# A change to a kernel

A Trainium2 kernel in raw Bass. Each change is traced through the code before it is run; then its result is given, and at the end why.

## The inputs

From the reference program:

~~~python
D_MODEL = 1024
BATCH = 1
SEQ = 256
DEPTH = 2
CTX_LEN = 256
GRID_W = 64
HEAD_DIM = 64
AXIS_DIM = HEAD_DIM // 2
ATTN_WIDTH = D_MODEL // 2
N_Q_HEADS = ATTN_WIDTH // HEAD_DIM
N_KV_HEADS = N_Q_HEADS // 4
KV_WIDTH = N_KV_HEADS * HEAD_DIM
FOURIER_WIDTH = D_MODEL // 4
FOURIER_GROUP = 64
N_FOURIER_GROUPS = FOURIER_WIDTH // FOURIER_GROUP
GMLP_WIDTH = D_MODEL // 4
GMLP_HEAD = 64
N_GMLP_HEADS = GMLP_WIDTH // GMLP_HEAD
CHUNK = 128
Q_BLOCK = 128
MIX_WIDTH = ATTN_WIDTH + FOURIER_WIDTH + GMLP_WIDTH
IN_WIDTH = ATTN_WIDTH + 2 * KV_WIDTH + FOURIER_WIDTH + 2 * GMLP_WIDTH
SPLITS = [ATTN_WIDTH, ATTN_WIDTH + KV_WIDTH, ATTN_WIDTH + 2 * KV_WIDTH,
          ATTN_WIDTH + 2 * KV_WIDTH + FOURIER_WIDTH,
          ATTN_WIDTH + 2 * KV_WIDTH + FOURIER_WIDTH + GMLP_WIDTH]
D_FF = 4 * D_MODEL
ROPE_THETA = 10000.0
EPS = 1e-6
MOBA_HEADS = 4
DIFF_HEADS = 4
DSA_HEADS = 4
DIFF_V_DIM = 2 * HEAD_DIM
IDX_HEADS = 8
IDX_DIM = 64
MOBA_BLOCK = 256
MOBA_TOPK = 3
def setup_inputs(seed=0):
    out = dict(first_inputs(seed))
    for name, value in second_inputs(seed + 1).items():
        if name != "x":
            out[name + "_2"] = value
    return out
def setup_inputs(seed=0):
    import zlib
    import numpy as np
    out = dict(_drawn_inputs(seed))
    spreads = {}
    factors = {'norm1_g': 5.821,
     'norm2_g': 3.144,
     'q_norm_g': 8.0,
     'k_norm_g': 8.0,
     'gmlp_v_g': 8.0,
     'b_spatial': 8.0,
     'q_norm_g_2': 11.096,
     'k_norm_g_2': 10.555,
     'diff_lambda_2': 3.998,
     'diff_subln_g_2': 8.0,
     'ffn_norm_g_2': 7.93}
    for name, (base, spread) in spreads.items():
        noise = np.random.default_rng([zlib.crc32(name.encode()), seed]).standard_normal(out[name].shape)
        drawn = base * np.exp(spread * noise) if base else spread * noise
        out[name] = __import__('jax').numpy.asarray(drawn.astype(out[name].dtype))
    for name, factor in factors.items():
        out[name] = (out[name] * factor).astype(out[name].dtype)
    return out
~~~

## The kernel

This version passes the check below. Parts that the changes do not touch are left out, as marked.

~~~python
from contextlib import ExitStack
import numpy as np
import concourse.bass as bass
from concourse import mybir
F32 = mybir.dt.float32
F32R = mybir.dt.float32r
BF16 = mybir.dt.bfloat16
ALU = mybir.AluOpType
ACT = mybir.ActivationFunctionType
AX = mybir.AxisListType
P = 128
D = 1024
KT = D // P
NT = 256
TT = NT // P
DH = 64
EPS = 1e-6
DEPTH = 2
# ... lines 19 to 22 left out
WIDE = KT // 2
# ... lines 24 to 34 left out
def constant_table():
# ... lines 36 to 43 left out
    norm = 1.0 / np.sqrt(NT * DH)
# ... lines 45 to 60 left out
        self.n, self.it, self.step, self.last = {}, None, {}, {}
# ... lines 62 to 67 left out
    def add(self, name, k=1):
        self.n[name] = self.n.get(name, 0) + k
    def begin(self, it, step):
        self.it, self.step, self.last = it, step, dict(self.n)
# ... lines 72 to 76 left out
        self.it, self.step = None, {}
def run_chunks(eng, n, count, per_chunk, body, tail=0, least=1):
# ... lines 79 to 96 left out
def build(nc, A, consts, out, debug=None):
    top = ExitStack()
    with top:
        def sb(name, shape, dt=F32, stack=top):
            return stack.enter_context(nc.sbuf_tensor(name, shape, dt))
        def sem(name):
            return top.enter_context(nc.semaphore(name))
        residual = sb("residual", [P, KT, 2 * NT])
        act_hi = sb("act_hi", [P, KT, NT], F32R)
        act_lo = sb("act_lo", [P, KT, NT], F32R)
# ... lines 107 to 111 left out
        for name, w in CONSTS.items():
            cols[name] = const[:, at:at + w]
            at += w
        ident, sel, mask = cols["ident"], cols["sel"], cols["mask"]
# ... lines 116 to 122 stand in the diff
        mod = sb("mod", [P, 48, 2])
        mscale = sb("mscale", [P, 2, KT, 2])
        norm_g = sb("norm_g", [P, 2, KT])
# ... lines 126 to 143 stand in the diff
            cond_raw = sb("cond_raw", [P, 4, KT, 2], stack=s)
            mod_rows = sb("mod_rows", [4, 4, CW], stack=s)
            bias_rows = sb("bias_rows", [6 * KT, P], stack=s)
        with ExitStack() as s:
# ... lines 148 to 161 left out
        with ExitStack() as s:
# ... lines 163 to 170 left out
            cos_g2 = sb("cos_g2", [P, 6, TT, DH], stack=s)
            sin_g2 = sb("sin_g2", [P, 6, TT, DH], stack=s)
# ... lines 173 to 176 left out
            with ExitStack() as s2:
                probs2 = sb("probs2", [P, 6, NT], stack=s2)
# ... lines 179 to 196 left out
        hidden = sem("hidden")
        residual_new = sem("residual_new")
# ... lines 199 to 212 left out
        params2_in = sem("params2_in")
# ... lines 214 to 226 left out
        rows_ready = sem("rows_ready")
# ... lines 228 to 247 left out
        lam_exp = sem("lam_exp")
        lam_sums = sem("lam_sums")
# ... lines 250 to 255 left out
        A_ = A
        TOTAL = [0]
        def program(ph):
            ph.load()
            ph.params(0)
            for l in range(DEPTH):
                ph.ada(l)
# ... lines 263 to 269 stand in the diff
                    ph.attend1(s)
                    ph.fourier()
# ... lines 272 to 290 stand in the diff
            ph.finish()
        PER_CHUNK = {}
        def tiles(ap, k):
            return ap.rearrange("p (k n) -> p k n", k=k)
        class Phases:
            def __init__(self, eng):
                self.e, self.n = eng, Tally()
                self.behind = ()
# ... lines 299 to 302 left out
            params2 = params
            def ada(self, l): self.chunks("ada", 24)
            def up(self, kind, count, w): self.chunks(kind, count)
            def down(self, kind, count, w, s, gate, norm_next):
                self.chunks("down", count)
                self.n.add("residual", KT)
            def chunks(self, kind, count):
                self.n.add("chunks", count)
                if kind in ("rows1", "rows2", "ada"):
                    self.n.add("drained_act", count)
                if kind == "relu2":
                    self.n.add("drained_act", count)
                    self.n.add("hidden", count)
                if kind == "silu":
# ... lines 317 to 323 stand in the diff
                self.n.add("chunks", len(plan))
                self.n.add("drained_act", len(plan))
            def attend1(self, s):
# ... lines 327 to 401 left out
        def items2():
            out = []
            for h in range(4):
                for qt in range(TT):
                    n = (qt + 1) * P
                    half = DH * (h % 2)
                    o = bank[6][half:half + DH, h // 2 * NT + qt * P:h // 2 * NT + (qt + 1) * P]
                    out.append(dict(scores=[(pair("mq", h, qt * P, n), pair("mk", h, 0, n), mask_b[:])], keys=qt + 1,
                                    v=[proj2[:, i, MV + h * DH:MV + (h + 1) * DH] for i in range(qt + 1)], o=o,
                                    done=(6, 0) if h == 3 and qt == TT - 1 else None))
            dsa = []
            for h in range(4):
                for qt in range(TT):
                    n = (qt + 1) * P
                    half = DH * (h % 2)
                    o = bank[7][half:half + DH, h // 2 * NT + qt * P:h // 2 * NT + (qt + 1) * P]
                    dsa.append(dict(scores=[(pair("sq", h, qt * P, n), pair("sk", h, 0, n), seen[:, qt, 0:n])],
                                    keys=qt + 1, o=o, done=(7, 6) if h == 3 and qt == TT - 1 else None,
                                    v=[proj2[:, i, SV + h * DH:SV + (h + 1) * DH] for i in range(qt + 1)]))
            for qt in range(TT):
                for h in range(4):
                    n = (qt + 1) * P
                    o = bank[7 - qt][:, h * P:(h + 1) * P]
                    out.append(dict(scores=[(pair("dq", 2 * h + i, qt * P, n), pair("dk", 2 * h + i, 0, n), mask_b[:])
                                            for i in range(2)],
                                    keys=qt + 1, o=o, diff=True, done=(7 - qt, ("rows", qt)) if h == 3 else None,
                                    v=[proj2[:, i, DV + h * P:DV + (h + 1) * P] for i in range(qt + 1)]))
            return out + dsa
        class Sync(Phases):
            def load(self):
                super().load()
                self.e.dma_start(rows_in[:, 0:TT, :], A_["x"][0].rearrange("(t p) n -> p t n", p=P)).then_inc(inputs_in, 16)
                self.e.dma_start(rows_in[:, TT:, :], A_["ctx"][0].rearrange("(t p) n -> p t n", p=P)).then_inc(inputs_in, 16)
# ... lines 435 to 457 left out
            def up(self, kind, count, w):
# ... lines 459 to 461 left out
                gate, up_ = (w[k][w["l"]].rearrange("(k p) n -> p k n", p=P) for k in ("w", "w2"))
# ... lines 463 to 495 left out
        class Pool(Phases):
            def load(self):
                super().load()
                nc.gpsimd.memset(ones[:], 1.0).then_inc(preset, 1)
                nc.gpsimd.memset(neg_half[:], -0.5).then_inc(preset, 1)
                for i, name in enumerate(("c", "c_ctx")):
                    src = A_["c"][0] if name == "c" else A_["c_ctx"]
                    self.e.dma_start(cond_raw[:, 0, :, i], src.rearrange("(k p) -> p k", p=P), allow_slow_non_contiguous=True).then_inc(cond_in, 16)
                self.e.wait_ge(preset, 2)
            def ada(self, l):
                if l == 0:
                    self.e.wait_ge(turned_out, 8)
                else:
                    self.e.wait_ge(residual_new, self.n("residual"))
                self.e.dma_start(bias_rows[:], A_["b_ada"][l].rearrange("(j p) -> j p", p=P)).then_inc(params_in, 16)
                super().ada(l)
            def params(self, l):
                e = self.e
                if l:
                    e.wait_ge(residual_new, self.n("residual"))
                for i, k in enumerate(("norm1_g", "norm2_g")):
                    e.dma_start(norm_g[:, i, :], A_[k][l].rearrange("(k p) -> p k", p=P), allow_slow_non_contiguous=True).then_inc(params_in, 16)
                at = 0
                for k, w in (("q_norm_g", DH), ("k_norm_g", DH), ("gmlp_v_g", 256)):
                    e.dma_start(gains1[:, at:at + w], A_[k][l:l + 1, :].broadcast_to([P, w])).then_inc(params_in, 16)
                    at += w
                e.dma_start(w_sp[:], A_["w_spatial"][l].rearrange("h p q -> p h q")).then_inc(params_in, 16)
                e.dma_start(b_sp[:], A_["b_spatial"][l].rearrange("h p -> p h"), allow_slow_non_contiguous=True).then_inc(params_in, 16)
# ... lines 524 to 543 stand in the diff
                    if step:
                        e.wait_ge(folded, 3 * n("norm") + step)
                    nc.gpsimd.tensor_tensor(o, a, b, ALU.add).then_inc(folded, 1)
                fold(0, 2, wide[:, 0:2, :], wide[:, 0:2, :], wide[:, 2:4, :])
                fold(1, 3, wide[:, 0:2, :], wide[:, 0:2, :], wide[:, 4:6, :])
                fold(2, 3, wide[:, 0:1, :], wide[:, 0:1, :], wide[:, 1:2, :])
                self.power(0, TT)
                n.add("norm", 1)
            def rows(self, plan, w, l):
                n, e = self.n, self.e
                n.add("tables", 1)
                e.wait_ge(tables_ready, n("tables"))
                r = m = 0
                for j, c in enumerate(plan):
                    n.add("drained_act", 1)
                    h = c.get("heads")
                    if h:
                        e.wait_ge(drained_act, n("drained_act"))
                        if r >= 2:
                            e.wait_ge(rows_ready, n("rows", r - 1))
                        x = h["x"]
                        nc.gpsimd.tensor_tensor(heads_of(tiles(h["a"][:, r % 2, 0:TT * h["n"] * DH], TT)), x,
                                                h["cos"].unsqueeze(2).broadcast_to([P, TT, h["n"], DH]), ALU.mult).then_inc(rope_cos, 1)
# ... lines 567 to 586 left out
        class Scalar(Phases):
# ... lines 588 to 590 left out
            def order(self, ins):
                ins.then_inc(act_order, 1)
                self.n.add("act_order", 1)
                self.e.wait_ge(act_order, self.n("act_order"))
            def split(self, k, halves=(0, 1)):
                n, e = self.n, self.e
                c = n.static("chunks") + k
                e.wait_ge(raw_loaded[c % RAW], self.loaded(c, k))
                for h in halves:
                    if 2 * c + h >= SPLIT:
                        e.wait_ge(multiplied, n("halves", 2 * k + h + 1 - SPLIT))
                    nc.scalar.copy(w_hi[:, (2 * c + h) % SPLIT, :], raw[:, c % RAW, h * 1024:(h + 1) * 1024]).then_inc(hi_ready, 1)
# ... lines 603 to 606 left out
            def stream(self, count, kind, drain, extra=None, tail=0, finish=None, early=False):
# ... lines 608 to 624 left out
            def catch_up(self):
                if self.behind:
                    self.split(1, self.behind)
                    self.behind = ()
            def load(self):
# ... lines 630 to 632 left out
                nc.scalar.activation(cond_raw[:, 1, :, :], cond_raw[:, 0, :, :], ACT.Exp, scale=-1.0).then_inc(cond_exp, 1)
# ... lines 634 to 642 left out
            def up(self, kind, count, w):
                n, e = self.n, self.e
                if kind == "relu2":
                    def drain(j, at):
                        if j >= 2:
                            e.wait_ge(hidden, n("hidden", -1))
# ... lines 649 to 655 left out
                    self.stream(count, kind, drain, dict(drained_act=1, hidden=1))
                else:
                    def drain(j, at):
                        if j >= 2:
                            e.wait_ge(hidden, n("hidden", -1))
                        ex = fa[:, j % 2, 0:NT]
                        self.order(nc.scalar.activation(ex, bank[j % 4][:, 0:NT], ACT.Exp, scale=-1.0))
                        nc.scalar.add(ex, ex, 1.0).then_inc(gate_exp, 1)
                    def finish(j, at):
                        n.add("hidden", 1)
# ... lines 666 to 668 left out
                        nc.scalar.copy(hid_hi[:, bass.ds(at, 1), :], tiles(fb[:, j % 2, 0:NT], 1)).then_inc(gate_hi, 1)
                    self.stream(count, kind, drain, dict(hidden=1, gated=1, act_order=1), finish=finish)
            def down(self, kind, count, w, s, gate, norm_next):
                n, e = self.n, self.e
                def finish(j, at):
                    if norm_next and j >= count - WIDE:
                        self.square(s, j - (count - WIDE), True)
                self.stream(count, kind, None, tail=WIDE, finish=finish, early=True)
                n.add("residual", KT)
            def square(self, s, c, updated):
                for k, w in ((2 * c, 2),) if c < WIDE - 1 else ((2 * c, 1), (2 * c + 1, 1)):
                    if updated:
# ... lines 681 to 687 stand in the diff
                        e.wait_ge(residual_new, n("residual"))
                    for c in range(WIDE):
                        self.square(s, c, False)
                self.catch_up()
                self.var0 += 1
                for k in range(KT):
                    e.wait_ge(modulated, KT * n("norm") + k + 1)
                    o, x = act_hi[:, k, :], wide[:, k, :]
                    if b == 1:
                        ins = nc.scalar.activation(o, x, ACT.Identity, bias=mod[:, 24 * which + k, s:s + 1])
                    else:
                        ins = nc.scalar.copy(o, x)
                    ins.then_inc(norm_hi, 1)
                n.add("norm", 1)
                n.add("pow", 1)
            def turn_out(self, dst, src, scale=None):
                n, e = self.n, self.e
                e.wait_ge(turned, n("turned", 1))
                if scale is None:
                    nc.scalar.copy(dst, src).then_inc(turned_out, 1)
                else:
                    nc.scalar.mul(dst, src, scale).then_inc(turned_out, 1)
                n.add("turned", 1)
            def mix_out(self, b, k):
                nc.scalar.copy(act_hi[:, k:k + 2, :], tiles(b, 2)).then_inc(mix_hi, 1)
            def rows(self, plan, w, l):
# ... lines 714 to 733 left out
                def finish(j, at):
                    if j < len(plan) and "gelu" in plan[j]:
                        e.wait_ge(gelu_in, n("gelus", 1))
                        g = gtmp[:, :, 256 * plan[j]["gelu"]:256 * (plan[j]["gelu"] + 1)]
                        nc.scalar.activation(g, g, ACT.Tanh, scale=float(np.sqrt(2 / np.pi))).then_inc(gelu_tanh, 1)
# ... lines 739 to 755 left out
            def attention(self, items, probs, probs_t):
                n, e = self.n, self.e
                s0, i0 = n.static("scores"), n.static("items")
                first = [0]
                for it in items:
                    first.append(first[-1] + len(it["scores"]))
                slots = probs.shape[1]
                def exps(j):
                    if j >= len(items):
                        return
                    for s in range(first[j], first[j + 1]):
                        width = items[j]["keys"] * P
                        e.wait_ge(max_ready, s0 + s + 1)
                        if s >= slots:
                            prev = next(x for x in range(len(items)) if first[x] <= s - slots < first[x + 1])
                            e.wait_ge(prob_turned, i0 + prev + 1)
                        nc.scalar.activation(probs[:, s % slots, 0:width], bank[s % 4][:, 0:width], ACT.Exp,
                                             bias=neg_max[:, s:s + 1], accum_out=total[:, s:s + 1]).then_inc(exped, 1)
                def out_(j):
                    done = items[j]["done"] if j >= 0 else None
                    if done and not isinstance(done[1], tuple):
                        e.wait_ge(mixed, i0 + j + 1)
                        self.mix_out(bank[done[0]][:], done[1])
                exps(0)
                exps(1)
                for j, it in enumerate(items):
                    exps(j + 2)
                    e.wait_ge(prob_turned, i0 + j + 1)
                    if j >= 3:
                        e.wait_ge(mixed, i0 + j - 2)
                    w = it["keys"]
                    nc.scalar.copy(probs_t[:, j % 3, 0:w, :], tiles(bank[4 + j % 2][:, 0:w * P], w)).then_inc(prob_t, 1)
                    out_(j - 2)
                out_(len(items) - 2)
                out_(len(items) - 1)
                n.add("scores", first[-1])
                n.add("items", len(items))
# ... lines 793 to 804 left out
            def spatial_gate(self):
                n, e = self.n, self.e
                self.turn_out(w_sp_t[:], tiles(bank[3][:], 4))
# ... lines 808 to 811 left out
            def attend2(self, l):
                n, e = self.n, self.e
                self.attention(items2(), probs2, probs_t2)
                for t in range(TT):
                    e.wait_ge(mix_full, 2 * n("gmlp") + 2 * l + t + 1)
                    self.mix_out(bank[4 + t][:], 2 + 2 * t)
                self.var0 += TT
                n.add("mix", 4)
# ... lines 820 to 826 stand in the diff
                    for t in range(TT):
                        e.wait_ge(turned, n("turned", 1))
                        for q in range(2):
# ... lines 830 to 832 left out
        class Vector(Phases):
            def order(self, ins):
                ins.then_inc(dve_order, 1)
                self.n.add("dve_order", 1)
                self.e.wait_ge(dve_order, self.n("dve_order"))
            def split(self, k, halves=(0, 1)):
                n, e = self.n, self.e
                c = n.static("chunks") + k
                for h in halves:
                    e.wait_ge(hi_ready, n("halves", 2 * k + h + 1))
                    slot = (2 * c + h) % SPLIT
                    nc.vector.tensor_tensor(w_lo[:, slot, :], raw[:, c % RAW, h * 1024:(h + 1) * 1024],
                                            w_hi[:, slot, :].bitcast(F32), ALU.subtract).then_inc(lo_ready, 1)
            def stream(self, count, drain, extra=None, tail=0, finish=None, early=False):
                n = self.n
                self.catch_up()
# ... lines 849 to 862 left out
            def catch_up(self):
                if self.behind:
                    self.split(1, self.behind)
                    self.behind = ()
            def load(self):
                n, e = self.n, self.e
                for k in range(KT):
                    e.wait_ge(turned, k + 1)
                    nc.vector.tensor_copy(residual[:, k, :], bank[k][:]).then_inc(turned_out, 1)
# ... lines 872 to 881 left out
                nc.vector.tensor_tensor(cond[:, :, 2:4], cond_raw[:, 2], cond[:, :, 0:2].bitcast(F32),
                                        ALU.subtract).then_inc(cond_ready, 1)
# ... lines 884 to 911 left out
            def up(self, kind, count, w):
                n, e = self.n, self.e
                if kind == "relu2":
# ... lines 915 to 917 left out
                    def finish(j, at):
# ... lines 919 to 922 left out
                        nc.vector.tensor_tensor(hid_lo[:, bass.ds(at * 2, 2), :], tiles(fb[:, j % 2, :], 2),
                                                hid_hi[:, bass.ds(at * 2, 2), :].bitcast(F32), ALU.subtract).then_inc(hidden, 1)
                    self.stream(count, drain, dict(drained_act=1, hidden=1, squared=1, dve_order=1), finish=finish)
                else:
                    def drain(j, at):
# ... lines 928 to 930 left out
                        self.order(nc.vector.tensor_tensor(ex, b[:, 0:NT], ex, ALU.mult))
                        nc.vector.tensor_tensor(f, b[:, NT:2 * NT], ex, ALU.mult).then_inc(gated, 1)
                    def finish(j, at):
                        f = fb[:, j % 2, 0:NT]
                        n.add("silus", 1)
                        n.add("hidden", 1)
                        n.add("gated", 1)
                        e.wait_ge(gate_hi, n("silus"))
                        nc.vector.tensor_tensor(hid_lo[:, bass.ds(at, 1), :], tiles(f, 1),
                                                hid_hi[:, bass.ds(at, 1), :].bitcast(F32), ALU.subtract).then_inc(hidden, 1)
                    self.stream(count, drain, dict(silus=1, hidden=1, gated=1, dve_order=2), finish=finish)
            def down(self, kind, count, w, s, gate, norm_next):
                n, e = self.n, self.e
                def finish(j, at):
                    c = j - (count - WIDE)
# ... lines 946 to 948 left out
                    for d in (2 * c, 2 * c + 1):
                        x = residual[:, d, s * NT:(s + 1) * NT]
                        src = tiles(bank[4 + c][:], 2)[:, d % 2, :]
                        if gate is None:
                            nc.vector.tensor_tensor(x, src, x, ALU.add).then_inc(residual_new, 1)
                        else:
# ... lines 955 to 963 stand in the diff
                e.wait_ge(rstd_ready, n("pow"))
# ... lines 965 to 970 stand in the diff
                    o, x, hi = act_lo[:, k, :], wide[:, k, :], act_hi[:, k, :].bitcast(F32)
                    if b == 1:
                        ins = nc.vector.scalar_tensor_tensor(o, x, mod[:, 24 * which + k, s:s + 1], hi, ALU.add, ALU.subtract)
                    else:
# ... lines 975 to 981 stand in the diff
                        low(k - 1)
                low(KT - 1)
                n.add("norm", 1)
            def mix_out(self, b, k):
# ... lines 986 to 988 left out
                nc.vector.tensor_tensor(act_lo[:, k:k + 2, :], tiles(b, 2), act_hi[:, k:k + 2, :].bitcast(F32),
                                        ALU.subtract).then_inc(mix_lo, 1)
# ... lines 991 to 993 left out
            def tables(self, b, cos_g, sin_g, gain):
                kinds = gain.shape[1]
                cos, sin = rope[b]
                nc.vector.tensor_tensor(cos_g[:], cos.unsqueeze(1).broadcast_to([P, kinds, TT, DH]),
                                        gain.unsqueeze(2).broadcast_to([P, kinds, TT, DH]), ALU.mult)
                axes = 2 if b == 1 else 1
                w = DH // axes // 2
                for a in range(axes):
                    for half in range(2):
                        lo, other = (2 * a + half) * w, (2 * a + 1 - half) * w
                        ins = nc.vector.tensor_tensor(
                            sin_g[:, :, :, lo:lo + w], sin[:, :, lo:lo + w].unsqueeze(1).broadcast_to([P, kinds, TT, w]),
                            gain[:, :, other:other + w].unsqueeze(2).broadcast_to([P, kinds, TT, w]), ALU.mult)
                ins.then_inc(tables_ready, 1)
            def rows(self, plan, w, l):
                n, e = self.n, self.e
                roped = [c["heads"] for c in plan if "heads" in c]
                block2 = roped[0]["block"] == 2
# ... lines 1012 to 1018 stand in the diff
                e.wait_ge(tables_ready, n("tables"))
                sines = {}
                norms = []
                def scratch_of(h, name, r):
                    return heads_of(tiles(h[name][:, r % 2, 0:TT * h["n"] * DH], TT))
                def first_half(j):
                    h, m = roped[j], n.static("head_squares") - m0
                    heads = h["n"]
                    if h["normed"]:
# ... lines 1028 to 1030 left out
                        self.order(nc.vector.tensor_reduce(v.rearrange("p (t h) -> p t h", t=TT), scratch_of(h, "sq", m), AX.X, ALU.add))
                        nc.vector.tensor_scalar(v, v, 1.0 / DH, EPS, ALU.mult, ALU.add).then_inc(var_ready, 1)
# ... lines 1033 to 1038 left out
                    if h["sin"] is None:
                        return
                    if j >= 2:
                        e.wait_ge(rows_ready, n("rows", j - 1))
# ... lines 1043 to 1058 left out
                def second_half(r):
# ... lines 1060 to 1072 left out
                    ins.then_inc(rows_ready, 1)
                def gelu_a(c, j):
# ... lines 1075 to 1080 left out
                    nc.vector.tensor_tensor(t, t, x, ALU.mult).then_inc(gelu_in, 1)
                def gelu_b(c):
# ... lines 1083 to 1089 left out
                    if g:
# ... lines 1091 to 1093 left out
                        nc.vector.tensor_scalar(v, v, 1.0 / DH, EPS, ALU.mult, ALU.add).then_inc(var_ready, 1)
                def gelu_c():
# ... lines 1096 to 1099 left out
                    nc.vector.tensor_tensor(gv, gv, gains1[:, 2 * DH:].unsqueeze(1).broadcast_to([P, TT, 256]),
                                            ALU.mult).then_inc(gates_ready, 1)
# ... lines 1102 to 1130 left out
            def index_score(self, i):
# ... lines 1132 to 1137 left out
                if h == 0:
                    ins = nc.vector.tensor_scalar(sc, relu_t[:, i % 2, 0:wd], wt, None, ALU.mult)
                else:
                    ins = nc.vector.scalar_tensor_tensor(sc, relu_t[:, i % 2, 0:wd], wt, sc, ALU.mult, ALU.add)
                ins.then_inc(logit_used, 1)
                e.wait_ge(logit_used, n("logits"))
                if h == IH - 1:
                    self.order(nc.vector.tensor_tensor(sc, sc, causal(t), ALU.add))
            def search(self, t):
                sc = score[:, t, 0:(t + 1) * P]
                self.order(nc.vector.max(best[:], sc))
                self.order(nc.vector.match_replace(sc, best[:], sc, TAKEN))
                self.round[t] += 1
# ... lines 1151 to 1157 stand in the diff
                for it in items:
                    first.append(first[-1] + len(it["scores"]))
                slots = probs.shape[1]
                def maxima(j):
                    if j >= len(items):
                        return
                    for s in range(first[j], first[j + 1]):
                        width = items[j]["keys"] * P
                        e.wait_ge(scored, s0 + s + 1)
                        nc.vector.tensor_reduce(neg_max[:, s:s + 1], bank[s % 4][:, 0:width], AX.X, ALU.max,
                                                negate=True).then_inc(max_ready, 1)
                def out_(j):
# ... lines 1170 to 1173 left out
                    elif done:
# ... lines 1175 to 1177 left out
                for j, it in enumerate(items):
                    s = first[j]
                    width = it["keys"] * P
                    a, b = probs[:, s % slots, 0:width], probs[:, (s + 1) % slots, 0:width]
# ... lines 1182 to 1188 stand in the diff
                        self.order(nc.vector.reciprocal(total[:, s:s + 1], total[:, s:s + 1]))
                        nc.vector.tensor_scalar(a, a, total[:, s:s + 1], None, ALU.mult).then_inc(prob_ready, 1)
                    maxima(j + 2)
                    if beside:
                        beside(j)
# ... lines 1194 to 1198 left out
            def attend1(self, s):
                self.attention(items1(s), probs1)
# ... lines 1201 to 1203 left out
            def spatial_gate(self):
                n, e = self.n, self.e
                e.wait_ge(spatial, n("gmlp", 1))
                for h in range(4):
                    u = gates[:, :, h * DH:(h + 1) * DH]
                    ins = nc.vector.scalar_tensor_tensor(u, tiles(bank[4][:, h * P:(h + 1) * P], TT), b_sp[:, h:h + 1], u,
                                                         ALU.add, ALU.mult)
                ins.then_inc(gates_ready, 1)
                self.mix_out(bank[5][:], 6)
                n.add("gmlp", 1)
                n.add("turned", 1)
            def params2(self, l):
# ... lines 1216 to 1230 stand in the diff
                    x = tiles(diff_rows[:, t, :], 4)
                    v = variance[:, 8 * t:8 * t + 4]
                    if part == 0:
                        e.wait_ge(diff_drained, TT * l + t + 1)
                        self.order(nc.vector.tensor_tensor(tiles(diff_sq[:], 4), x, x, ALU.mult))
                        self.order(nc.vector.tensor_reduce(v, tiles(diff_sq[:], 4), AX.X, ALU.add))
                        nc.vector.tensor_scalar(v, v, 1.0 / (2 * DH), EPS, ALU.mult, ALU.add).then_inc(var_ready, 1)
# ... lines 1238 to 1251 stand in the diff
        class Tensor(Phases):
            def three(self, o, w, x, first):
                for i, (a, b) in enumerate(((0, 0), (0, 1), (1, 0))):
                    ins = nc.tensor.matmul(o, w[a], x[b], start=first and i == 0, stop=True, skip_group_check=True)
                return ins
            def stream(self, count, multiply, free=None, extra=None, tail=0, after=None):
                n, e = self.n, self.e
                def body(j, at):
                    if free is not None and (j >= 4 or n.it is not None):
# ... lines 1261 to 1267 left out
                    if free is not None:
# ... lines 1269 to 1272 left out
                if free is not None:
                    per[free[1]] = 1
                run_chunks(e, n, count, per, body, tail, 4 if free is not None else 1)
# ... lines 1276 to 1287 left out
            def ada(self, l):
# ... lines 1289 to 1311 left out
                nc.tensor.transpose(bank[3][:, 0:6 * KT], bias_rows[:], ident[0:6 * KT, 0:6 * KT]).then_inc(bias_turned, 1)
            def up(self, kind, count, w):
                n, e = self.n, self.e
                def multiply(j, at, h, hi, lo):
                    for k in range(4):
                        if j == 0:
                            e.wait_ge(norm_lo, KT * (n("norm") - 1) + 4 * h + k + 1)
                        x = [a[:, 4 * h + k, :] for a in (act_hi, act_lo)]
                        for t in range(2):
                            ins = self.three(tiles(bank[j % 4][:], 2)[:, t, :], [tiles(v, 4)[:, k, t * P:(t + 1) * P] for v in (hi, lo)],
                                             x, h == 0 and k == 0 and t == 0)
                    return ins
                self.stream(count, multiply, (drained_act, "drained_act") if kind == "relu2" else (gated, "gated"))
                n.add("hidden", count)
# ... lines 1326 to 1337 stand in the diff
                            ins = self.three(tiles(bank[4 + d // 2][:], 2)[:, d % 2:d % 2 + 1, :], [v[:, d * P:(d + 1) * P] for v in (hi, lo)],
                                             x, j == 0 and h == 0 and d % 2 == 0)
                        return ins
                    for k in range(4):
                        x = [a[:, 2 * count - KT + 4 * h + k, :] for a in src]
                        for t in range(2):
                            ins = self.three(tiles(bank[4 + c][:], 2)[:, t, :], [tiles(v, 4)[:, k, t * P:(t + 1) * P] for v in (hi, lo)],
                                             x, count == WIDE and h == 0 and k == 0 and t == 0)
# ... lines 1346 to 1352 stand in the diff
                        e.wait_ge(folded, 3 * (n("norm") + 1))
                    else:
                        e.wait_ge(squares, 5 * n("norm") + 3 + i)
                    for t in range(TT):
                        ins = nc.tensor.matmul(bank[0][:, t:t + 1], wide[:, k, t * P:(t + 1) * P], ones[:, 0:1],
                                               start=i == 0 and t == 0, stop=True, skip_group_check=True)
                ins.then_inc(sums, 1)
                e.wait_ge(rstd_diag, n("norm", 1))
                nc.tensor.matmul(bank[1][:, 0:NT], ones[:], diag[:].rearrange("p t n -> p (t n)"), start=True, stop=True).then_inc(rstd_wide, 1)
                n.add("norm", 1)
                n.add("pow", 1)
# ... lines 1364 to 1371 left out
            def rows(self, plan, w, l):
                n, e = self.n, self.e
                roped = [c["heads"] for c in plan if "heads" in c]
                def multiply(j, at, h, hi, lo):
                    wd = plan[j]["wd"]
                    for k in range(4):
                        if j == 0:
                            e.wait_ge(norm_lo, KT * (n("norm") - 1) + 4 * h + k + 1)
# ... lines 1380 to 1384 left out
                def after(j, at):
                    if 0 <= j - 2 < len(roped):
                        e.wait_ge(rows_ready, n("rows", 1))
# ... lines 1388 to 1403 left out
            def attention(self, items, probs, probs_t):
# ... lines 1405 to 1495 left out
            def attend2(self, l):
# ... lines 1497 to 1502 left out
                for t in range(TT):
                    e.wait_ge(rows_ready, n("rows", TT))
# ... lines 1505 to 1512 left out
            def finish(self):
                n, e = self.n, self.e
                for i in range(2):
                    e.wait_ge(residual_new, n("residual", 4 * (i - 1)))
# ... lines 1517 to 1557 left out
~~~

## The check

Each version is built for the chip and then run in the instruction-level simulator with its race detector on. The run must end, and the outputs must be finite and agree with the reference within bounds. A version can fail by a data race, a semaphore race, a deadlock, NaN or inf, wrong values, a read of memory that it has not written, or a refusal by the build. The simulator fills memory that was never written with NaN and refuses most reads of bytes that still belong to an earlier tile.

## Change 1, to the kernel above

~~~diff
--- before.py
+++ after.py
@@ -116,7 +116,7 @@
         dft_n = cols["dft_n"].rearrange("p (t n) -> p t n", t=TT)
         rope = {b: [cols[f"{f}{b}"].rearrange("p (t d) -> p t d", t=TT) for f in ("cos", "sin")] for b in (1, 2)}
         ones = sb("ones", [P, P])
-        neg_half = sb("neg_half", [P, DH])
+        neg_half = sb("neg_half", [P, 16])
         cond = sb("cond", [P, KT, P], F32R)
         k_t = sb("k_t", [P, NKV1, 2 * NT])
         v_rows = sb("v_rows", [P, 2 * TT, NKV1 * DH])
@@ -126,18 +126,18 @@
         gains1 = sb("gains1", [P, 2 * DH + 256])
         w_sp = sb("w_sp", [P, 4, P])
         b_sp = sb("b_sp", [P, 4])
-        norm2_g = sb("norm2_g", [P, 2, KT])
-        gains2 = sb("gains2", [P, 3, 2, DH])
-        lam_in = sb("lam_in", [P, 4 * DH])
-        sub_g = sb("sub_g", [P, 2 * DH])
+        norm2_g = sb("norm2_g", [P, DEPTH, 2, KT])
+        gains2 = sb("gains2", [P, DEPTH, 3, 2, DH])
+        lam_in = sb("lam_in", [P, DEPTH, 4 * DH])
+        sub_g = sb("sub_g", [P, DEPTH, 2 * DH])
         variance = sb("variance", [P, DH])
         rstd = sb("rstd", [P, DH])
         diag = sb("diag", [P, TT, P])
         ident_b = sb("ident_b", [P, P], BF16)
         mask_b = sb("mask_b", [P, P], BF16)
-        neg_max = sb("neg_max", [P, 64])
-        total = sb("total", [P, 64])
-        lam = sb("lam", [P, 8])
+        neg_max = sb("neg_max", [P, 32])
+        total = sb("total", [P, 32])
+        lam = sb("lam", [P, DEPTH, 8])
         best = sb("best", [P, 8])
         with ExitStack() as s:
             rows_in = sb("rows_in", [P, 2 * TT, D], stack=s)
@@ -263,7 +263,7 @@
                 ph.modulation(l)
                 for s in (1, 0):
                     kv_only = s == 1 and l == DEPTH - 1
-                    ph.norm(s, 1, 0, False)
+                    ph.norm(s, 1, 0, False, l)
                     ph.rows(rows1(s, kv_only), A_["w_in"], l)
                     if kv_only:
                         continue
@@ -272,19 +272,21 @@
                     ph.spatial_gate()
                     ph.down("mix", D // P // 2, dict(w=A_["w_out"], l=l), s, 16, True)
                     if debug == ("wout", l, s): return ph.finish()
-                    ph.norm(s, 1, 1, True)
+                    ph.norm(s, 1, 1, True, l)
+                    if l == DEPTH - 1:
+                        for i in range(DEPTH):
+                            ph.params2(i)
                     ph.up("relu2", FF1 // CW, dict(w=A_["w_mlp1"], l=l, base=0))
                     ph.down("hidden", FF1 // P // 2, dict(w=A_["w_mlp2"], l=l), s, 40, l == DEPTH - 1)
                     if debug == ("layer", l, s): return ph.finish()
                 if l + 1 < DEPTH:
                     ph.params(l + 1)
             for l in range(DEPTH):
-                ph.params2(l)
-                ph.norm(0, 2, 0, True)
+                ph.norm(0, 2, 0, True, l)
                 ph.rows(rows2(), A_["w_in_2"], l)
                 ph.attend2(l)
                 ph.down("mix", D // P // 2, dict(w=A_["w_out_2"], l=l), 0, None, True)
-                ph.norm(0, 2, 1, True)
+                ph.norm(0, 2, 1, True, l)
                 ph.up("silu", FF2 // P, dict(w=A_["w_gate_2"], w2=A_["w_up_2"], l=l, base=0))
                 ph.down("hidden", FF2 // P // 2, dict(w=A_["w_down_2"], l=l), 0, None, l < DEPTH - 1)
                 if debug == ("layer2", l, 0): return ph.finish()
@@ -317,7 +319,7 @@
                     self.n.add("gated", count)
                     self.n.add("hidden", count)
             def modulation(self, l): self.n.add("mod", 1)
-            def norm(self, s, b, which, summed):
+            def norm(self, s, b, which, summed, l):
                 self.n.add("norm", 1)
                 self.n.add("pow", 1)
             def rows(self, plan, w, l):
@@ -524,20 +526,18 @@
                 super().params(l)
             def params2(self, l):
                 e = self.e
-                if l:
-                    e.wait_ge(residual_new, self.n("residual"))
                 for i, k in enumerate(("attn_norm_g_2", "ffn_norm_g_2")):
-                    e.dma_start(norm2_g[:, i, :], A_[k][l].rearrange("(k p) -> p k", p=P), allow_slow_non_contiguous=True).then_inc(params2_in, 16)
+                    e.dma_start(norm2_g[:, l, i, :], A_[k][l].rearrange("(k p) -> p k", p=P), allow_slow_non_contiguous=True).then_inc(params2_in, 16)
                 for i, k in enumerate(("q_norm_g_2", "k_norm_g_2")):
-                    e.dma_start(gains2[:, :, i, :], A_[k][l:l + 1].broadcast_to([P, 3, DH])).then_inc(params2_in, 16)
-                e.dma_start(tiles(lam_in[:], 4), A_["diff_lambda_2"][l:l + 1].broadcast_to([P, 4, DH])).then_inc(params2_in, 16)
-                e.dma_start(sub_g[:], A_["diff_subln_g_2"][l:l + 1, :].broadcast_to([P, P])).then_inc(params2_in, 16)
+                    e.dma_start(gains2[:, l, :, i, :], A_[k][l:l + 1].broadcast_to([P, 3, DH])).then_inc(params2_in, 16)
+                e.dma_start(tiles(lam_in[:, l], 4), A_["diff_lambda_2"][l:l + 1].broadcast_to([P, 4, DH])).then_inc(params2_in, 16)
+                e.dma_start(sub_g[:, l], A_["diff_subln_g_2"][l:l + 1, :].broadcast_to([P, P])).then_inc(params2_in, 16)
                 self.n.add("params", 1)
             def power(self, at, w):
                 self.e.wait_ge(var_ready, self.n("pow", 1))
                 nc.gpsimd.tensor_tensor(rstd[:, at:at + w], variance[:, at:at + w], neg_half[:, 0:w], ALU.pow).then_inc(rstd_ready, 1)
                 self.n.add("pow", 1)
-            def norm(self, s, b, which, summed):
+            def norm(self, s, b, which, summed, l):
                 n, e = self.n, self.e
                 def fold(step, squared_, o, a, b):
                     e.wait_ge(squares, 5 * n("norm") + squared_)
@@ -681,7 +681,7 @@
                         self.e.wait_ge(residual_new, self.n("residual", k + w))
                     nc.scalar.activation(wide[:, k:k + w, :], residual[:, k:k + w, s * NT:(s + 1) * NT],
                                          ACT.Square).then_inc(squares, 1)
-            def norm(self, s, b, which, summed):
+            def norm(self, s, b, which, summed, l):
                 n, e = self.n, self.e
                 if not summed:
                     if n.static("residual"):
@@ -820,7 +820,7 @@
             def params2(self, l):
                 super().params2(l)
                 self.e.wait_ge(lam_sums, l + 1)
-                nc.scalar.activation(lam[:, 2:4], lam[:, 0:2], ACT.Exp).then_inc(lam_exp, 1)
+                nc.scalar.activation(lam[:, l, 2:4], lam[:, l, 0:2], ACT.Exp).then_inc(lam_exp, 1)
             def finish(self):
                 n, e = self.n, self.e
                 for i in range(2):
@@ -955,9 +955,11 @@
                             nc.vector.scalar_tensor_tensor(x, src, mod[:, gate + d, s:s + 1], x, ALU.mult, ALU.add).then_inc(residual_new, 1)
                 self.stream(count, None, None, WIDE, finish, True)
                 n.add("residual", KT)
-            def norm(self, s, b, which, summed):
-                n, e = self.n, self.e
-                self.catch_up()
+            def norm(self, s, b, which, summed, l):
+                n, e = self.n, self.e
+                if len(self.behind) > 1:
+                    self.split(1, (0,))
+                    self.behind = (1,)
                 e.wait_ge(sums, n("norm", 1))
                 nc.vector.tensor_scalar(variance[:, 0:TT], bank[0][:, 0:TT], 1.0 / D, EPS, ALU.mult, ALU.add).then_inc(var_ready, 1)
                 n.add("pow", 1)
@@ -965,6 +967,7 @@
                 for t in range(TT):
                     ins = nc.vector.tensor_scalar(diag[:, t, :], ident, rstd[:, t:t + 1], None, ALU.mult)
                 ins.then_inc(rstd_diag, 1)
+                self.catch_up()
                 e.wait_ge(rstd_wide, n("norm", 1))
                 def low(k):
                     e.wait_ge(norm_hi, KT * n("norm") + k + 1)
@@ -975,7 +978,7 @@
                         ins = nc.vector.tensor_tensor(o, x, hi, ALU.subtract)
                     ins.then_inc(norm_lo, 1)
                 for k in range(KT):
-                    scale = mscale[:, which, k, s:s + 1] if b == 1 else norm2_g[:, which, k:k + 1]
+                    scale = mscale[:, which, k, s:s + 1] if b == 1 else norm2_g[:, l, which, k:k + 1]
                     nc.vector.scalar_tensor_tensor(wide[:, k, :], residual[:, k, s * NT:(s + 1) * NT], scale, bank[1][:, 0:NT],
                                                    ALU.mult, ALU.mult).then_inc(modulated, 1)
                     if k:
@@ -1012,7 +1015,7 @@
                 k0 = n.static("drained_act")
                 m0 = n.static("head_squares")
                 if block2:
-                    self.tables(2, cos_g2, sin_g2, gains2[:].rearrange("p i k d -> p (i k) d"))
+                    self.tables(2, cos_g2, sin_g2, gains2[:, l].rearrange("p i k d -> p (i k) d"))
                 else:
                     self.tables(1, cos_g1, sin_g1, tiles(gains1[:, 0:2 * DH], 2))
                 n.add("tables", 1)
@@ -1151,7 +1154,7 @@
                 if self.round[t] == TOPK // 8:
                     self.order(nc.vector.tensor_scalar(sc, sc, TAKEN / 2, MASKED, ALU.is_gt, ALU.mult))
                     nc.vector.tensor_tensor(seen[:, t, 0:(t + 1) * P], sc, causal(t), ALU.add).then_inc(seen_ready, 1)
-            def attention(self, items, probs, beside=None):
+            def attention(self, items, probs, beside=None, l=0):
                 n, e = self.n, self.e
                 s0, i0 = n.static("scores"), n.static("items")
                 first = [0]
@@ -1182,7 +1185,7 @@
                     e.wait_ge(exped, s0 + first[j + 1])
                     if it.get("diff"):
                         self.order(nc.vector.reciprocal(total[:, s:s + 2], total[:, s:s + 2]))
-                        self.order(nc.vector.tensor_tensor(total[:, s + 1:s + 2], total[:, s + 1:s + 2], lam[:, 4:5], ALU.mult))
+                        self.order(nc.vector.tensor_tensor(total[:, s + 1:s + 2], total[:, s + 1:s + 2], lam[:, l, 4:5], ALU.mult))
                         self.order(nc.vector.tensor_scalar(b, b, total[:, s + 1:s + 2], None, ALU.mult))
                         nc.vector.scalar_tensor_tensor(a, a, total[:, s:s + 1], b, ALU.mult, ALU.subtract).then_inc(prob_ready, 1)
                     else:
@@ -1216,15 +1219,15 @@
                 super().params2(l)
                 n, e = self.n, self.e
                 self.layer2 = l
-                e.wait_ge(params2_in, 96 * (l + 1))
-                lv = lam_in[:].rearrange("p (a b d) -> p a b d", a=2, b=2)
+                e.wait_ge(params2_in, 96 * DEPTH)
+                lv = lam_in[:, l].rearrange("p (a b d) -> p a b d", a=2, b=2)
                 self.order(nc.vector.tensor_tensor(lv[:, :, 0, :], lv[:, :, 0, :], lv[:, :, 1, :], ALU.mult))
-                nc.vector.tensor_reduce(lam[:, 0:2], lv[:, :, 0, :], AX.X, ALU.add).then_inc(lam_sums, 1)
+                nc.vector.tensor_reduce(lam[:, l, 0:2], lv[:, :, 0, :], AX.X, ALU.add).then_inc(lam_sums, 1)
                 e.wait_ge(lam_exp, l + 1)
                 init = 0.8 - 0.6 * float(np.exp(-0.3 * l))
-                self.order(nc.vector.tensor_tensor(lam[:, 4:5], lam[:, 2:3], lam[:, 3:4], ALU.subtract))
-                self.order(nc.vector.tensor_scalar(lam[:, 4:5], lam[:, 4:5], init, None, ALU.add))
-                self.order(nc.vector.tensor_scalar(sub_g[:], sub_g[:], 1.0 - init, None, ALU.mult))
+                self.order(nc.vector.tensor_tensor(lam[:, l, 4:5], lam[:, l, 2:3], lam[:, l, 3:4], ALU.subtract))
+                self.order(nc.vector.tensor_scalar(lam[:, l, 4:5], lam[:, l, 4:5], init, None, ALU.add))
+                self.order(nc.vector.tensor_scalar(sub_g[:, l], sub_g[:, l], 1.0 - init, None, ALU.mult))
             def attend2(self, l):
                 n, e = self.n, self.e
                 def norm_rows(t, part):
@@ -1238,14 +1241,14 @@
                         return
                     self.power()
                     self.order(nc.vector.tensor_tensor(x, x, rstd[:, 8 * t:8 * t + 4].unsqueeze(2).broadcast_to([P, 4, P]), ALU.mult))
-                    nc.vector.tensor_tensor(x, x, sub_g[:].unsqueeze(1).broadcast_to([P, 4, P]), ALU.mult).then_inc(rows_ready, 1)
+                    nc.vector.tensor_tensor(x, x, sub_g[:, l].unsqueeze(1).broadcast_to([P, 4, P]), ALU.mult).then_inc(rows_ready, 1)
                 def beside(j):
                     if j < TOPK // 8:
                         self.search(1)
                     for k, (t, part) in {18: (0, 0), 19: (0, 1), 20: (1, 0), 21: (1, 1)}.items():
                         if j == k:
                             norm_rows(t, part)
-                self.attention(items2(), probs2, beside)
+                self.attention(items2(), probs2, beside, l)
                 n.add("rows", TT)
                 for t in range(TT):
                     self.mix_out(bank[4 + t][:], 2 + 2 * t)
@@ -1326,12 +1329,15 @@
             def down(self, kind, count, w, s, gate, norm_next):
                 n, e = self.n, self.e
                 src = (act_hi, act_lo) if kind == "mix" else (hid_hi, hid_lo)
+                last_hidden = KT if gate is None else KT // 2
                 def multiply(j, at, h, hi, lo):
                     if j == 0 and kind == "mix":
                         e.wait_ge(mix_lo, n("mix", h - 1))
-                    elif j == 0 and h == 0:
+                    c = j - (count - WIDE)
+                    if kind == "hidden" and h == 0 and j == 0:
+                        e.wait_ge(hidden, n("hidden", 1 - last_hidden))
+                    if kind == "hidden" and h == 0 and c == 0:
                         e.wait_ge(hidden, n("hidden"))
-                    c = j - (count - WIDE)
                     if c < 0:
                         x = [a[:, bass.ds(at * 2 + h, 1), :] for a in src]
                         for d in range(KT):
@@ -1346,7 +1352,7 @@
                     return ins
                 self.stream(count, multiply, tail=WIDE)
                 n.add("residual", KT)
-            def norm(self, s, b, which, summed):
+            def norm(self, s, b, which, summed, l):
                 n, e = self.n, self.e
                 for i, k in enumerate((0, KT - 2, KT - 1)):
                     if i == 0:
~~~

### Trace

1. Hunks in order.
 - `neg_half` goes from 64 to 16 columns.
 - `norm2_g`, `gains2`, `lam_in`, `sub_g` and `lam` gain a DEPTH axis, while `neg_max` and `total` go from 64 to 32 columns.
 - `norm` takes `l` on every engine.
 - Both `params2` calls move to between the last block-1 `norm` and `up`.
 - Pool `params2` loses its `residual_new` wait.
 - Scalar and Vector index `lam` by `l`.
 - Vector `norm` defers part of its weight split past `rstd_diag`.
 - Vector scale, tables and `attention` use `l`, and Vector `params2` waits for `96 * DEPTH`.
 - Tensor `down` splits its `hidden` wait in two.

2. Does `neg_half[:, 0:w]` still cover every `w` of Pool's `power`? The norm call has `w` = TT = 2. A chunk half is 1024 columns holding four 256-wide k tiles, so a chunk has at most 4 heads of 64 and `w` is at most TT*4 = 8. The gmlp norm has 256/64 = 4 heads, also 8, and a diff row group has 4. The row calls themselves are left out, but 16 columns cover these widths. The memset writes the whole narrowed tile.

3. Do 32 columns hold all scores? In `items2` the first group is 4 heads x 2 tiles = 8 items of one score, columns 0 to 7. The diff group is 2 x 4 items of two scores, columns 8 to 23. `dsa` has 8 single scores, columns 24 to 31. The last diff item uses `total[:, 22:24]`, and the last item uses column 31. The fit is exact. `items1` is left out; with 8 query heads and 2 query tiles its count would be 16.

4. Views: `lam_in[:, l]` is [P, 256], so `tiles(.., 4)` gives [P, 4, 64], matching the broadcast source. `gains2[:, l, :, i, :]` is [P, 3, 64], and `gains2[:, l]` is [P, 3, 2, 64], which suits "p i k d". `norm2_g[:, l, i, :]` is [P, 8], and `sub_g[:, l]` is [P, 128]. Per partition, growth is 64 + 1536 + 1024 + 512 + 32 = 3168 bytes and shrinkage is 192 + 128 + 128 = 448, for a net 2720. The total cannot be formed from the printed allocations.

5. How often does the moved `params2` run? For l = 1 and s = 1, `kv_only` takes the `continue`. For l = 1 and s = 0, `for i in range(DEPTH)` runs 0 then 1, once each. Every engine follows the same `program`, so the order agrees. The new calls come after `params(1)` and `modulation(1)`, as the old ones did.

6. Pool issues 12 DMAs, each adding 16 to `params2_in`, for a total of 192. Can a partial sum pass the wait? All 12 share one semaphore and may land in any order, so a wait for 96 would be ambiguous. The code waits for `96 * DEPTH` = 192, which only the full set can reach; the Trainium skill's DMA page says only the complete count means the data landed. The removed `residual_new` wait protected layer 0's values from being overwritten by layer 1. The layers now have disjoint slices and the tiles are allocated from the top stack, so no earlier reader of those bytes remains.

7. The `lam` chain for i = 0: Vector multiplies in `lam_in[:, 0]` under `order`, then the reduce writes `lam[:, 0, 0:2]` and raises `lam_sums` to 1. Scalar waits for `l + 1` = 1, writes `lam[:, 0, 2:4]` and raises `lam_exp` to 1. Vector waits for 1, then makes column 4 and scales `sub_g[:, 0]`, each under `order`. For i = 1 the values are 2 and 2. Could this deadlock before `up`? Pool's DMAs wait on no consumer. Scalar has ended its `norm` loop, for which Vector issued every `modulated`, and Vector ended its own loop. The handshake advances on both engines.

8. Later readers: `norm2_g[:, l]`, `gains2[:, l]`, `lam[:, l, 4:5]` and `sub_g[:, l]` are read by Vector in the printed code, and Vector has itself passed the 192 wait. The same-engine writes to `lam` and `sub_g` are closed by `order`. The `l=0` default in `attention` reaches only `attend1`; `attend2` passes `l`.

9. One leftover: `self.layer2 = l` now ends at 1 before block-2 layer 0, where it used to be 0. No printed line reads `layer2`; `norm_rows` uses `TT * l + t + 1` with `l` from `attend2`'s own argument. Any reader would be in left-out lines, so this stays an unknown.

10. Vector `norm`: with `behind` = (0, 1), half 0 is split first, `behind` becomes (1,), and `catch_up` after `rstd_diag` splits half 1. With one half behind, it is simply deferred. Do counts shift? `split` uses `n.static("chunks")` and `n("halves", ...)`. Only `pow` changes in between, and halves remain in order, so each `hi_ready` target is as before.

11. Can the deferred split stall? It waits for `hi_ready`, raised by Scalar's `catch_up`, which precedes Scalar's `modulated` waits. The early half waits for the same Scalar block, whose squares need only residual updates from earlier. Tensor's norm needs squares, `folded` and `rstd_diag`; the last is issued before the deferred half. Tensor consumes these weights only in the stream after `norm`, by which time `catch_up` has run. No cycle is found.

12. Tensor `down` for relu2: `up` has 4096/256 = 16 chunks, each raising `hidden` once for two k tiles. `last_hidden` is 4, so at j = 0 the wait is total - 3, meaning 13 chunks or tiles 0 to 25. `down` has count 16 and WIDE 4. At j = 0 it reads tiles 0 and 1; at j = 6 it reads 12 and 13; at j = 11 it reads 22 and 23. All are below 26. At j = 12, c = 0 and h = 0, and the full wait precedes tiles 24 to 31.

13. Silu: one tile per increment and `gate` is None, so `last_hidden` is 8. With T tiles the first wait is T - 7. The early part reads up to T - 9, which needs T - 8. The tail begins at T - 8 behind the full wait. If count equalled WIDE, both waits would run at j = 0.

14. Does counting imply contiguous tiles? The `hid_lo` subtract on Vector raises `hidden` in chunk order. Vector is strict FIFO by the Trainium skill's tensor page, and each subtract reads the `hid_hi` of its chunk (for silu after `gate_hi`). So a count m covers tiles in order, high and low. A single incrementing stream leaves no alternative way to meet the value.

15. What else did the full wait protect? Tensor now writes banks 4 to 7 while Vector and Scalar still drain `bank[j % 4]`, banks 0 to 3. These are different banks, so there is no collision. Banks 4 to 7 were last read by the `mix` down, whose `residual_new` updates feed the intervening norm that Tensor waited through. Later use of banks 0 and 1 by `norm` follows the full wait at c = 0. Weight slots keep their `lo_ready` and `multiplied` ordering. Scalar and Vector reach their own `down` after `up`, needing no Tensor step beyond `up`, so early matmuls do not block them.

16. Weighing: no printed fault survives. The riskiest new access is the early read of `hid_hi` and `hid_lo`, closed by `e.wait_ge(hidden, n("hidden", 1 - last_hidden))` with a margin of one increment, plus the full wait at c = 0. The remaining doubts are the hidden readers of `layer2`, the unseen widths and the space total. The forecast is a pass.

Verdict before the run: it passes the check (chance of passing: 85 in 100).

### Result

The version passed the check.

## Why change 1 passed

A near version failed with a semaphore race:

~~~text
SemaphoreRace: DVE (I-6214) waits for semaphore $129 params2_in >= 96, which can be met by Pool (I-1332) (incremented it to 16), Pool (I-1333) (incremented it to 32), Pool (I-1334) (incremented it to 48), Pool (I-1335) (incremented it to 64), Pool (I-1336) (incremented it to 80), Pool (I-1337) (incremented it to 96) and also by Pool (I-1338) (incremented it to 112), Pool (I-1339) (incremented it to 128), Pool (I-1340) (incremented it to 144), Pool (I-1341) (incremented it to 160), Pool (I-1342) (incremented it to 176), Pool (I-1343) (incremented it to 192): on hardware the wait may pass after either.
~~~

From that version to this one:

~~~diff
--- before.py
+++ after.py
@@ -1220,5 +1220,5 @@
                 n, e = self.n, self.e
                 self.layer2 = l
-                e.wait_ge(params2_in, 96 * (l + 1))
+                e.wait_ge(params2_in, 96 * DEPTH)
                 lv = lam_in[:, l].rearrange("p (a b d) -> p a b d", a=2, b=2)
                 self.order(nc.vector.tensor_tensor(lv[:, :, 0, :], lv[:, :, 0, :], lv[:, :, 1, :], ALU.mult))
~~~

The change could most easily have broken at Vector's wait on `params2_in`. Each `params2` call issues six DMAs, each adding 16, so a layer contributes 96 and both layers 192.

Before the change, `if l: e.wait_ge(residual_new, self.n("residual"))` held Pool's layer 1 DMAs until layer 0's residual updates. Those updates came after Vector's wait for 96, so only the first six DMAs could meet it. The change deletes that wait and runs `for i in range(DEPTH): ph.params2(i)`, so all twelve DMAs can be in flight together.

The near version kept `96 * (l + 1)`. The message shows the result: the DVE wait `>= 96` can be met by I-1332 to I-1337 and also by I-1338 to I-1343. Vector could then read `lam_in[:, 0]` before layer 0's data had landed.

`e.wait_ge(params2_in, 96 * DEPTH)` asks for 192, which only all twelve increments reach. The rule is in the message, and the DMA page of the Trainium skill agrees: two DMAs in flight that share a semaphore can fill each other's count, and only the full count means that all data landed. The per-layer slices make the deleted wait unnecessary for overwriting.

On a chip. No chip run of this version is shown, and a pass in the simulator leaves that open.

The trace in hindsight. The forecast was right. Step 6 decided it: it counted twelve DMAs and 192, said that a wait for 96 would be ambiguous, and closed the doubt with `96 * DEPTH`. The near version's message confirms that ambiguity.

Step 16 named the early `hidden` read as riskiest; its margin of one increment recounts correctly (12 needed, 13 awaited for relu2). The pass settles, for the simulator, the open doubts about space, `layer2` and the narrowed widths. Step 2 (head widths), step 9 (`layer2`) and the `items1` count in step 3 rested partly on left-out lines, as did the chunk counts in steps 12 and 13.

To carry over. When a change hoists DMA batches that share one semaphore and drops the wait between them, recount what can be in flight at each consumer's wait: a threshold below the total of all batches no longer names a particular batch if a later batch's increments are ordered neither after the wait nor after the increments that it counts.
